# Feed-forward step order moved one pair ahead, with the residual stream in one tile loaded by fewer, larger transfers

A Trainium2 kernel in Tile, reviewed for correctness before it was run.

## The reference

~~~python
import jax, jax.numpy as jnp
from jax import lax
import numpy as np
D_MODEL = 1024
BATCH = 1
SEQ = 512
DEPTH = 2
CHUNK = 64
N_EVEN = (DEPTH + 1) // 2
N_ODD = DEPTH // 2
EPS = 1e-6
ROPE_THETA = 10000.0
GM_GROUPS = 4
GM_GROUP_DIM = 128
GM_WIDTH = GM_GROUPS * GM_GROUP_DIM
GM_BLOCK = 128
MLA_HEADS = 8
MLA_Q_RANK = 384
MLA_KV_RANK = 256
MLA_NOPE = 64
MLA_ROPE = 32
MLA_V = 64
MLA_QK = MLA_NOPE + MLA_ROPE
ATTN_BLOCK = 128
EVEN_IN = 2 * GM_WIDTH + MLA_Q_RANK + MLA_KV_RANK + MLA_ROPE
EVEN_MIX = GM_WIDTH + MLA_HEADS * MLA_V
RET_HEADS = 4
RET_QK = 256
RET_V = 512
ODD_IN = 2 * RET_HEADS * RET_QK + 2 * RET_HEADS * RET_V
ODD_MIX = RET_HEADS * RET_V
D_FF = -(-8 * D_MODEL // (3 * 256)) * 256
kernel_name = "hybrid_gmlp_mla_retention_trunk"
def rmsnorm(x, g):
    xf = x.astype(jnp.float32)
    y = xf * lax.rsqrt(jnp.mean(xf * xf, axis=-1, keepdims=True) + EPS)
    return (y * g.astype(jnp.float32)).astype(x.dtype)
def rope(x, pos):
    half = x.shape[-1] // 2
    inv = ROPE_THETA ** (-jnp.arange(half, dtype=jnp.float32) / half)
    ang = pos.astype(jnp.float32)[:, None] * inv[None, :]
    cos = jnp.cos(ang)[None, :, None, :]
    sin = jnp.sin(ang)[None, :, None, :]
    xf = x.astype(jnp.float32)
    x1, x2 = xf[..., :half], xf[..., half:]
    return jnp.concatenate([x1 * cos - x2 * sin, x2 * cos + x1 * sin], axis=-1).astype(x.dtype)
def spatial_gating(u, v, v_norm, w_s, b_s):
    B, S, _ = u.shape
    n = S // GM_BLOCK
    v = rmsnorm(v.reshape(B, S, GM_GROUPS, GM_GROUP_DIM), v_norm)
    cid = jnp.arange(GM_BLOCK) // CHUNK
    w = jnp.where((cid[None, :] <= cid[:, None])[None], w_s, 0)
    vb = v.reshape(B, n, GM_BLOCK, GM_GROUPS, GM_GROUP_DIM)
    s = jnp.einsum('gts,bnsgc->bntgc', w, vb) + b_s.T[:, :, None]
    ub = u.reshape(B, n, GM_BLOCK, GM_GROUPS, GM_GROUP_DIM)
    return (ub * s).reshape(B, S, GM_WIDTH)
def block_causal_attention(q, k, v):
    S = q.shape[1]
    scale = MLA_QK ** -0.5
    chunk_id = jnp.arange(S) // CHUNK
    outs = []
    for start in range(0, S, ATTN_BLOCK):
        end = start + ATTN_BLOCK
        s = jnp.einsum('bqhd,bkhd->bhqk', q[:, start:end], k[:, :end]).astype(jnp.float32) * scale
        mask = chunk_id[None, :end] <= chunk_id[start:end, None]
        p = jax.nn.softmax(jnp.where(mask, s, -jnp.inf), axis=-1).astype(v.dtype)
        outs.append(jnp.einsum('bhqk,bkhd->bqhd', p, v[:, :end]))
    return jnp.concatenate(outs, axis=1)
def mla(c_q, c_kv, k_pe, q_a_norm, w_uq, kv_a_norm, w_ukv, q_norm, k_norm, pos):
    B, S, _ = c_q.shape
    q = (rmsnorm(c_q, q_a_norm) @ w_uq).reshape(B, S, MLA_HEADS, MLA_QK)
    kv = (rmsnorm(c_kv, kv_a_norm) @ w_ukv).reshape(B, S, MLA_HEADS, MLA_NOPE + MLA_V)
    k = jnp.concatenate([kv[..., :MLA_NOPE],
                         jnp.broadcast_to(k_pe[:, :, None, :], (B, S, MLA_HEADS, MLA_ROPE))], axis=-1)
    v = kv[..., MLA_NOPE:]
    q = rmsnorm(q, q_norm)
    k = rmsnorm(k, k_norm)
    q = jnp.concatenate([q[..., :MLA_NOPE], rope(q[..., MLA_NOPE:], pos)], axis=-1)
    k = jnp.concatenate([k[..., :MLA_NOPE], rope(k[..., MLA_NOPE:], pos)], axis=-1)
    o = block_causal_attention(q, k, v)
    return o.reshape(B, S, MLA_HEADS * MLA_V)
def even_mixer(h, w_in, gm_v_norm, gm_w_s, gm_b_s, q_a_norm, w_uq, kv_a_norm, w_ukv,
               q_norm, k_norm, w_out, pos):
    z = h @ w_in
    o1 = GM_WIDTH
    o2 = 2 * GM_WIDTH
    o3 = o2 + MLA_Q_RANK
    o4 = o3 + MLA_KV_RANK
    u = jax.nn.gelu(z[..., :o1])
    v = jax.nn.gelu(z[..., o1:o2])
    a = spatial_gating(u, v, gm_v_norm, gm_w_s, gm_b_s)
    b = mla(z[..., o2:o3], z[..., o3:o4], z[..., o4:], q_a_norm, w_uq, kv_a_norm, w_ukv,
            q_norm, k_norm, pos)
    return jnp.concatenate([a, b], axis=-1) @ w_out
def retention(q, k, v):
    B, S, H, dk = q.shape
    dv = v.shape[-1]
    n = S // CHUNK
    lg = jnp.log(1.0 - 2.0 ** (-5.0 - jnp.arange(H, dtype=jnp.float32)))
    j = jnp.arange(CHUNK, dtype=jnp.float32)
    diff = j[:, None] - j[None, :]
    dmask = jnp.where(diff >= 0, jnp.exp(lg[:, None, None] * jnp.maximum(diff, 0.0)), 0.0)
    xi = jnp.exp(lg[:, None] * (j + 1.0))[None, :, :, None]
    zeta = jnp.exp(lg[:, None] * (CHUNK - 1.0 - j))[None, :, :, None]
    g_chunk = jnp.exp(lg * CHUNK)[None, :, None, None]
    def to_chunks(t):
        return t.astype(jnp.float32).reshape(B, n, CHUNK, H, -1).transpose(1, 0, 3, 2, 4)
    qc = to_chunks(q)
    kc = to_chunks(k) * (dk ** -0.5)
    vc = to_chunks(v)
    def step(state, inp):
        qi, ki, vi = inp
        a = jnp.einsum('bhjd,bhmd->bhjm', qi, ki) * dmask
        o = jnp.einsum('bhjm,bhme->bhje', a, vi) + jnp.einsum('bhjd,bhde->bhje', qi, state) * xi
        state = state * g_chunk + jnp.einsum('bhmd,bhme->bhde', ki * zeta, vi)
        return state, o
    state0 = jnp.zeros((B, H, dk, dv), jnp.float32)
    _, o = lax.scan(step, state0, (qc, kc, vc))
    return o.transpose(1, 0, 3, 2, 4).reshape(B, S, H, dv)
def odd_mixer(h, w_in, out_norm, w_out, pos):
    B, S, _ = h.shape
    nq = RET_HEADS * RET_QK
    nv = RET_HEADS * RET_V
    z = h @ w_in
    q = rope(z[..., :nq].reshape(B, S, RET_HEADS, RET_QK), pos)
    k = rope(z[..., nq:2 * nq].reshape(B, S, RET_HEADS, RET_QK), pos)
    v = z[..., 2 * nq:2 * nq + nv].reshape(B, S, RET_HEADS, RET_V)
    g = z[..., 2 * nq + nv:]
    o = rmsnorm(retention(q, k, v), out_norm)
    o = o.reshape(B, S, nv).astype(h.dtype) * jax.nn.silu(g)
    return o @ w_out
def swiglu(h, w_gate, w_up, w_down):
    return (jax.nn.silu(h @ w_gate) * (h @ w_up)) @ w_down
def setup_inputs(seed: int = 0) -> dict:
    key = jax.random.key(seed)
    ks = jax.random.split(key, 24)
    f32 = jnp.float32
    def w(k, shape, fan_in):
        return jax.random.normal(k, shape, f32) * (fan_in ** -0.5)
    def gain(k, shape):
        return 1.0 + 0.1 * jax.random.normal(k, shape, f32)
    return {
        "x": jax.random.normal(ks[0], (BATCH, SEQ, D_MODEL), f32),
        "norm_mix": gain(ks[1], (DEPTH, D_MODEL)),
        "norm_ffn": gain(ks[2], (DEPTH, D_MODEL)),
        "even_w_in": w(ks[3], (N_EVEN, D_MODEL, EVEN_IN), D_MODEL),
        "gm_v_norm": gain(ks[4], (N_EVEN, GM_GROUPS, GM_GROUP_DIM)),
        "gm_w_s": w(ks[5], (N_EVEN, GM_GROUPS, GM_BLOCK, GM_BLOCK), GM_BLOCK),
        "gm_b_s": gain(ks[6], (N_EVEN, GM_GROUPS, GM_BLOCK)),
        "mla_q_a_norm": gain(ks[7], (N_EVEN, MLA_Q_RANK)),
        "mla_w_uq": w(ks[8], (N_EVEN, MLA_Q_RANK, MLA_HEADS * MLA_QK), MLA_Q_RANK),
        "mla_kv_a_norm": gain(ks[9], (N_EVEN, MLA_KV_RANK)),
        "mla_w_ukv": w(ks[10], (N_EVEN, MLA_KV_RANK, MLA_HEADS * (MLA_NOPE + MLA_V)), MLA_KV_RANK),
        "mla_q_norm": gain(ks[11], (N_EVEN, MLA_QK)),
        "mla_k_norm": gain(ks[12], (N_EVEN, MLA_QK)),
        "even_w_out": w(ks[13], (N_EVEN, EVEN_MIX, D_MODEL), EVEN_MIX),
        "odd_w_in": w(ks[14], (N_ODD, D_MODEL, ODD_IN), D_MODEL),
        "ret_out_norm": gain(ks[15], (N_ODD, RET_HEADS, RET_V)),
        "odd_w_out": w(ks[16], (N_ODD, ODD_MIX, D_MODEL), ODD_MIX),
        "ffn_w_gate": w(ks[17], (DEPTH, D_MODEL, D_FF), D_MODEL),
        "ffn_w_up": w(ks[18], (DEPTH, D_MODEL, D_FF), D_MODEL),
        "ffn_w_down": w(ks[19], (DEPTH, D_FF, D_MODEL), D_FF),
    }
def reference(x, norm_mix, norm_ffn, even_w_in, gm_v_norm, gm_w_s, gm_b_s,
              mla_q_a_norm, mla_w_uq, mla_kv_a_norm, mla_w_ukv, mla_q_norm, mla_k_norm,
              even_w_out, odd_w_in, ret_out_norm, odd_w_out,
              ffn_w_gate, ffn_w_up, ffn_w_down):
    pos = jnp.arange(x.shape[1])
    for l in range(DEPTH):
        i = l // 2
        h = rmsnorm(x, norm_mix[l])
        if l % 2 == 0:
            mix = even_mixer(h, even_w_in[i], gm_v_norm[i], gm_w_s[i], gm_b_s[i],
                             mla_q_a_norm[i], mla_w_uq[i], mla_kv_a_norm[i], mla_w_ukv[i],
                             mla_q_norm[i], mla_k_norm[i], even_w_out[i], pos)
        else:
            mix = odd_mixer(h, odd_w_in[i], ret_out_norm[i], odd_w_out[i], pos)
        x = x + mix
        h = rmsnorm(x, norm_ffn[l])
        x = x + swiglu(h, ffn_w_gate[l], ffn_w_up[l], ffn_w_down[l])
    return x
_drawn_inputs = setup_inputs
def setup_inputs(seed=0):
    import zlib
    import numpy as np
    out = dict(_drawn_inputs(seed))
    spreads = {}
    factors = {'mla_q_a_norm': 5.007, 'mla_kv_a_norm': 3.423, 'mla_q_norm': 3.027, 'mla_k_norm': 4.822}
    for name, (base, spread) in spreads.items():
        noise = np.random.default_rng([zlib.crc32(name.encode()), seed]).standard_normal(out[name].shape)
        drawn = base * np.exp(spread * noise) if base else spread * noise
        out[name] = __import__('jax').numpy.asarray(drawn.astype(out[name].dtype))
    for name, factor in factors.items():
        out[name] = (out[name] * factor).astype(out[name].dtype)
    return out
~~~

## The kernel before

This version passed the check below.

Parts that the change does not touch are left out, as marked.

~~~python
from contextlib import ExitStack
import numpy as np
import concourse.bass as bass
import concourse.tile as tile
from concourse import mybir
from concourse._compat import with_exitstack
from concourse.masks import make_identity
F32 = mybir.dt.float32
F32R = mybir.dt.float32r
AF = mybir.ActivationFunctionType
ALU = mybir.AluOpType
AX = mybir.AxisListType
P = 128
D = 1024
S = 512
KD = D // P
NT = S // P
EPS = 1e-6
FF = 2816
MF = FF // P
H0 = 8
NOPE = 64
ROPE = 32
QK0 = 96
RH = 4
NEG = -1e30
PAIRS = MF // 2
FF_PARTS = ((0, 4), (4, 8), (8, 11))
def ffn_steps():
    steps = [("whole", 0)]
    for p0, p1 in FF_PARTS:
        for p in range(max(p0, 1), p1):
            if p == 1:
                steps.append(("A11", p))
            steps += [("S1", p), ("S2", p), ("A12", p), ("S3", p)]
            if p + 1 < PAIRS:
                steps.append(("A11", p + 1))
            steps += [("A22", p), ("S4", p)]
        steps.append(("down", (p0, p1)))
    return steps
def tape_spec():
    out = []
    c = lambda a, n: np.arange(a, a + n)
    def load(name, k0, nk, cols, streams=False):
        key = (name, k0, int(cols[0]))
        block = (key, [(name, k0 + k, cols) for k in range(nk)], streams)
        out.append((key, ("load", block), nk, len(cols)))
    for m in range(2):
        load("even_w_in", 0, 8, c(1408 + 128 * m, 128))
    for m in range(3):
        load("even_w_in", 0, 8, c(1024 + 128 * m, 128))
    for k in range(0, 8, 2):
        load("even_w_in", k, 2, c(512, 512), True)
    head = np.arange(8)[:, None] * 128
    load("mla_w_ukv", 0, 2, (head + np.arange(64)[None]).ravel(), True)
    load("mla_w_ukv", 0, 2, (head + 64 + np.arange(64)[None]).ravel(), True)
    for k in range(3):
        load("mla_w_uq", k, 1, c(0, 768), True)
    for m in range(4):
        load("even_w_in", 0, 8, c(128 * m, 128))
    for k in (0, 4):
        for m in range(4):
            load("even_w_out", k, 4, c(256 * m, 256))
    def ffn(layer):
        gate, up, down = (f"ffn_w_{n}{layer}" for n in ("gate", "up", "down"))
        def block(i, j, p):
            cols = c(256 * p + 128 * i, 128)
            pieces = [(w, 2 * k + j, cols) for k in range(KD // 2) for w in (gate, up)]
            return ((gate, p, i, j), pieces, False)
        for name, p in ffn_steps():
            key = (layer, p, name)
            if name == "whole":
                for m in (2 * p, 2 * p + 1):
                    for w in (gate, up):
                        load(w, 0, 8, c(128 * m, 128))
                continue
            if name == "down":
                k0, k1 = 2 * p[0], 2 * p[1]
                for m in range(8):
                    load(down, k0, k1 - k0, c(128 * m, 128))
                continue
            how = {
                "A11": ("load", block(0, 0, p)),
                "A12": ("load", block(0, 1, p)),
                "A22": ("load", block(1, 1, p)),
                "S1": ("sum", block(1, 0, p), block(1, 1, p)),
                "S3": ("sum", block(1, 0, p), block(0, 0, p)),
                "S2": ("add", (layer, p, "A11"), (layer, p, "S1")),
                "S4": ("add", (layer, p, "A12"), (layer, p, "S2")),
            }[name]
            out.append((key, how, KD // 2, 256))
    def odd_out(h):
        for m in range(4):
            load("odd_w_out", 4 * h, 4, c(256 * m, 256))
    ffn(0)
    for h in range(RH):
        for base in (0, 1024):
            for m in range(2):
                load("odd_w_in", 0, 8, c(base + 256 * h + 128 * m, 128))
        for k in range(0, 8, 2):
            load("odd_w_in", k, 2, c(2048 + 512 * h, 512), True)
        for m in range(4):
            load("odd_w_in", 0, 8, c(4096 + 512 * h + 128 * m, 128))
        if h:
            odd_out(h - 1)
# ... lines 106 to 116 left out
CHUNK = 1024
HALF = 256
SHORT = 64
# ... lines 120 to 131 left out
class Tape:
    DEPTH = 4
# ... lines 134 to 140 left out
    def load(self, pieces=1):
# ... lines 142 to 144 left out
        hi = self.parts.tile([P, CHUNK], F32R, name="w_hi")
        lo = self.parts.tile([P, CHUNK], F32R, name="w_lo")
        if how[0] == "add":
            t = self.raws.pop(how[1])
            nc.vector.tensor_tensor(t[:, :w], t[:, :w], self.raws[how[2]][:, :w], op=ALU.add)
        else:
            t = self.raw.tile([P, CHUNK], F32, name="w_raw")
        self.raws[key] = t
        src = []
        if how[0] != "add":
            for b in how[1:]:
                at = self.begin[b[0]]
                src.append(self.wtape[at : at + P * w].rearrange("(p w) -> p w", p=P))
        for i in range(pieces):
            c = slice(i * w // pieces, (i + 1) * w // pieces)
            if src:
                nc.sync.dma_start(out=t[:, c], in_=src[0][:, c])
            for more in src[1:]:
                nc.gpsimd.dma_start(out=t[:, c], in_=more[:, c], accum_op=ALU.add)
            nc.scalar.copy(hi[:, c], t[:, c])
            nc.vector.tensor_tensor(
                lo[:, c], t[:, c], hi[:, c].bitcast(F32), op=ALU.subtract
            )
        view = lambda x: x[:, :w].rearrange("p (k n) -> p k n", k=nk)
        self.made.append((view(hi), view(lo)))
    def next(self):
        if len(self.made) == self.at:
            self.load()
        got = self.made[self.at]
        self.made[self.at] = None
        self.at += 1
        return got
    def ahead(self):
        while len(self.made) < min(self.at + self.DEPTH, len(self.spec)):
            self.load()
@with_exitstack
def trunk_kernel(ctx: ExitStack, tc: tile.TileContext, a: dict, out: bass.AP):
    nc = tc.nc
    const = ctx.enter_context(tc.tile_pool(name="const", bufs=1))
    parts = ctx.enter_context(tc.tile_pool(name="parts", bufs=Tape.DEPTH))
    res = ctx.enter_context(tc.tile_pool(name="res", bufs=1))
    small = ctx.enter_context(tc.tile_pool(name="small", bufs=4))
    norm = ctx.enter_context(tc.tile_pool(name="norm", bufs=1))
    hres = ctx.enter_context(tc.tile_pool(name="hres", bufs=1))
    ps = ctx.enter_context(tc.tile_pool(name="ps", bufs=8, space=bass.MemoryType.PSUM))
    env = {}
    def new_tmp(stack, bufs=2):
        env["tmp"] = stack.enter_context(tc.tile_pool(name="tmp", bufs=bufs, reuse_waits="tile"))
    def tmp(shape, name, **kw):
        return env["tmp"].tile(shape, F32, name=name, **kw)
    def bank(name="bank"):
        return ps.tile([P, S], F32, name=name, tag="bank")
    tape = Tape(nc, parts, a["wtape"])
    def new_raw(stack, bufs):
        tape.raw = stack.enter_context(tc.tile_pool(name="raw", bufs=bufs))
    gains = const.tile([P, 4, KD], F32, name="gains")
    nc.scalar.dma_start(out=gains, in_=a["gains"])
    x = [res.tile([P, S], F32, name=f"x{k}") for k in range(KD)]
    ident = const.tile([P, P], F32, name="ident")
    make_identity(nc, ident)
    ones = const.tile([P, P], F32, name="ones")
    nc.vector.memset(ones, 1.0)
    mhalf = const.tile([P, 1], F32, name="mhalf")
    nc.vector.memset(mhalf, -0.5)
    table = const.tile([P, 1], F32, name="table")
    nc.scalar.activation(table, mhalf, AF.Square)
    warm = bank("warm")
    for _ in range(12):
        nc.tensor.matmul(warm[:, :P], ones, ones, start=True, stop=True)
    def f32(t):
        return t.bitcast(F32)
    def split(dst_hi, dst_lo, src):
        nc.scalar.copy(dst_hi, src)
        nc.vector.tensor_tensor(dst_lo, src, f32(dst_hi), op=ALU.subtract)
    def mm3(acc, stat, mov, start, stop, d=HALF):
        (sh, sl), (mh, ml) = stat, [turns(m, d) for m in mov]
        nc.tensor.matmul(acc, sh, mh, start=start, stop=False)
        nc.tensor.matmul(acc, sh, ml, start=False, stop=False)
        nc.tensor.matmul(acc, sl, mh, start=False, stop=stop)
    def rsqrt(r, v, count):
        nc.vector.tensor_scalar(r, v, 1.0 / count, EPS, op0=ALU.mult, op1=ALU.add)
        half = mhalf[:, None, :].to_broadcast(r.shape) if len(r.shape) == 3 else mhalf.to_broadcast(r.shape)
        nc.gpsimd.tensor_tensor(r, r, half, op=ALU.pow)
    class Norm:
        def __init__(self):
            self.acc = None
        def add(self, t):
            if self.acc is None:
                self.acc = norm.tile([P, S], F32, name="ssum", bufs=2)
                nc.scalar.activation(self.acc, t, AF.Square)
                return
            sq = norm.tile([P, S], F32, name="sq", bufs=2)
            nc.scalar.activation(sq, t, AF.Square)
            nc.vector.tensor_tensor(self.acc, self.acc, sq, op=ALU.add)
        def columns(self, count):
            acc = bank("ps_norm")
            for i in range(NT):
                cols = slice(i * P, (i + 1) * P)
                nc.tensor.transpose(acc[:, cols], self.acc[:, cols], ident)
            self.r = small.tile([P, NT], F32, name="rs_r4")
            nc.vector.tensor_reduce(
                self.r, acc.rearrange("p (i f) -> p i f", i=NT), axis=AX.X, op=ALU.add
            )
            rsqrt(self.r, self.r, count)
        def rows(self, keep, name="R"):
            acc = bank("ps_norm")
            for i in range(NT):
                nc.tensor.matmul(
                    acc[:, i * P : (i + 1) * P],
                    self.r[:, i : i + 1].to_broadcast([P, P]),
                    ident,
                    start=True,
# ... lines 257 to 259 left out
            r = keep.tile([P, S], F32, name=name)
            nc.scalar.copy(r, acc)
            return r
        def kept_columns(self, keep):
            r = keep.tile([P, NT], F32, name="rcol")
            nc.vector.tensor_copy(r, self.r[:, :NT])
            return r
    def h_tiles(k):
        return (
            hres.tile([P, S], F32R, name=f"h_hi{k}"),
            hres.tile([P, S], F32R, name=f"h_lo{k}"),
        )
    def scaled_parts(which, k):
        hi, lo = h_tiles(k)
        g = gains[:, which, k : k + 1]
# ... lines 275 to 279 left out
    def project(h, n=1, name="ps_mm", d=HALF):
        w = [tape.next() for _ in range(n)]
        accs = [bank(name) for _ in range(n)]
        nk = w[0][0].shape[1]
        for k in range(nk):
            for (hi, lo), acc in zip(w, accs):
                mm3(acc, (hi[:, k, :], lo[:, k, :]), h[k], k == 0, k == nk - 1, d)
        tape.ahead()
        return accs[0] if n == 1 else accs
    def project_tokens(h, nchunks, nk, hooks=()):
        accs = [bank("ps_tok") for _ in range(NT)]
        total = nchunks * nk
        for c in range(nchunks):
            hi, lo = tape.next()
            for i in range(NT):
                for k in range(nk):
                    kk = c * nk + k
                    th, tl = h[kk]
                    tok = slice(i * P, (i + 1) * P)
                    mm3(accs[i], (th[:, tok], tl[:, tok]), (hi[:, k, :], lo[:, k, :]), kk == 0, kk == total - 1, SHORT)
            tape.ahead()
            if c < len(hooks):
                hooks[c]()
        return accs
    def residual(k, acc):
        nc.vector.tensor_tensor(plain(x[k]), undone(acc), plain(x[k]), op=ALU.add)
    def out_part(y, between=(), late=True):
        for m in range(0, 4, 2):
            w = [tape.next(), tape.next()]
            accs = [[None, None] for _ in w]
            hook = between[m // 2] if m // 2 < len(between) else None
            def part(j, mm, ks):
                if accs[j][mm] is None:
                    accs[j][mm] = bank("ps_mm")
                hi, lo = w[j]
                cols = slice(mm * P, (mm + 1) * P)
                for k in ks:
                    mm3(accs[j][mm], (hi[:, k, cols], lo[:, k, cols]), y[k], k == 0, k == 3)
            four = [(j, mm) for j in range(2) for mm in range(2)]
            if late and m == 0:
                for j, mm in four[:2]:
                    part(j, mm, range(3))
                if hook:
                    hook()
                for j, mm in four[2:]:
                    part(j, mm, range(3))
            for j, mm in four:
                part(j, mm, [3] if late and m == 0 else range(4))
                if (j, mm) == four[0] and hook and not (late and m == 0):
                    hook()
                if (j, mm) == four[3]:
                    tape.ahead()
                yield 2 * (m + j) + mm, accs[j][mm]
    with ExitStack() as e:
        new_raw(e, 3)
        h = []
        for k in range(KD):
            nc.sync.dma_start(out=x[k], in_=a["xT"][k * P : (k + 1) * P, :])
            if k == 0:
                tape.load(pieces=4)
            h.append(scaled_parts(0, k))
        tape.load(pieces=2)
        tape.ahead()
        new_tmp(e)
        ev = e.enter_context(tc.tile_pool(name="ev", bufs=1, reuse_waits="tile"))
        early = e.enter_context(ExitStack())
        ea = early.enter_context(tc.tile_pool(name="ea", bufs=1, reuse_waits="tile"))
        ea2 = early.enter_context(tc.tile_pool(name="ea2", bufs=2, reuse_waits="tile"))
        ss = Norm()
        for k in range(KD):
            ss.add(x[k])
        vgain = ev.tile([P, 4], F32, name="vgain")
        cgain = ev.tile([P, 5], F32, name="cgain")
        qkg = ev.tile([P, 2, QK0], F32, name="qkg")
        rope0 = ea.tile([P, NT, 2, ROPE], F32, name="rope0")
        nc.gpsimd.dma_start(out=cgain, in_=a["lat_gT"])
        wk = ea.tile([P, KD, ROPE], F32, name="wk")
        nc.gpsimd.dma_start(out=wk, in_=a["kpe_w"])
        nc.gpsimd.dma_start(
            out=qkg, in_=a["qk_g"].rearrange("(o j) f -> o j f", o=1).broadcast_to([P, 2, QK0])
        )
        nc.gpsimd.dma_start(out=rope0, in_=a["rope0"])
        nc.gpsimd.dma_start(out=vgain, in_=a["gm_gT"])
        lat, latp = [], []
        def latent(acc):
            t = ea.tile([P, S], F32, name=f"lat{len(lat)}")
            nc.vector.tensor_tensor(plain(t), undone(acc), plain(R), op=ALU.mult)
            lat.append(t)
            return t
        def latent_parts(j, r):
            t = lat[j]
            hi = ea.tile([P, S], F32R, name=f"lat_hi{j}")
            lo = ea.tile([P, S], F32R, name=f"lat_lo{j}")
            nc.vector.scalar_tensor_tensor(
                t, t, cgain[:, j : j + 1], r, op0=ALU.mult, op1=ALU.mult
            )
            split(hi, lo, t)
            latp.append((hi, lo))
        kv_ss, q_ss = Norm(), Norm()
        accs = [project(h) for _ in range(3)]
        ss.columns(D)
        rcol = ss.kept_columns(ev)
        accs.append(project(h))
        R = ss.rows(norm)
        for acc in accs[:2]:
            kv_ss.add(latent(acc))
        q_ss.add(latent(accs[2]))
        q_ss.add(latent(accs[3]))
        q_ss.add(latent(project(h)))
        nc.vector.tensor_tensor(
            wk, wk, gains[:, 0, :, None].to_broadcast([P, KD, ROPE]), op=ALU.mult
        )
        acc = bank("ps_kpe")
        for k in range(KD):
            c = k % 4 * ROPE
            nc.tensor.matmul(acc[c : c + ROPE, :], wk[:, k, :], x[k], start=(k < 4), stop=(k >= 4))
        kpe_t = ea.tile([P, S], F32, name="kpe_t")
        nc.vector.tensor_tensor(kpe_t, acc, R, op=ALU.mult)
        fold = ea.tile([P, ROPE], F32, name="fold")
        nc.vector.tensor_reduce(
            fold, ident.rearrange("p (c f) -> p f c", f=ROPE), axis=AX.X, op=ALU.add
        )
        ropes = []
        for j in range(2):
            t = rope0 if j == 1 else ea.tile([P, NT, 2, ROPE], F32, name="rope_q")
            g_half = qkg[:, j, NOPE:].rearrange("p (s f) -> p s f", s=2)
            over = lambda v, n: v.to_broadcast([P, NT, n])
            nc.gpsimd.tensor_tensor(t[:, :, 0, :], rope0[:, :, 0, :], over(qkg[:, j, None, NOPE:], ROPE), op=ALU.mult)
            nc.gpsimd.tensor_tensor(t[:, :, 1, :16], rope0[:, :, 1, :16], over(g_half[:, 1, None, :], 16), op=ALU.mult)
            nc.gpsimd.tensor_tensor(t[:, :, 1, 16:], rope0[:, :, 1, 16:], over(g_half[:, 0, None, :], 16), op=ALU.mult)
            ropes.append(t)
        def finish(norm_of, js):
            r = norm_of.rows(ea2, "Rl")
            for j in js:
                latent_parts(j, r)
        def second():
            finish(kv_ss, range(2))
# ... lines 417 to 429 left out
        kpe = ea.tile([P, NT, ROPE], F32, name="kpe")
        nc.vector.tensor_copy(kpe, kpT[:, : NT * ROPE].rearrange("p (i f) -> p i f", i=NT))
        vn = []
        vsum = ev.tile([P, NT, 4], F32, name="vsum")
        for i, acc in enumerate(vacc):
            v = ev.tile([P, 4, P], F32, name=f"vn{i}")
# ... lines 436 to 450 left out
        def head_sums(src, dst, n):
            w = src.shape[1] * n
            sq = ea.tile([P, S], F32, name="sq_heads", bufs=2)
# ... lines 454 to 458 left out
        for i in range(NT):
            s1 = small.tile([P, 1], F32, name="s1")
            junk = tmp([P, ROPE], "junk")
            nc.scalar.activation(junk, kpe[:, i, :], AF.Square, accum_out=s1)
            kr = ea.tile([P, 1, ROPE], F32, name=f"kr{i}")
            rope_heads(kr, kpe[:, i : i + 1, :], ropes[1][:, i], 1)
            k_rope.append((s1, kr))
        for i, acc in enumerate(project_tokens(latp[:2], 1, 2)):
            acc = acc.rearrange("p (h f) -> p h f", h=H0)
            kk = ev.tile([P, H0, QK0], F32, name=f"kk{i}")
            sv = small.tile([P, 8], F32, name="rs_v")
# ... lines 470 to 476 left out
            nc.vector.tensor_copy(kk[:, :, NOPE:], kr.to_broadcast([P, H0, ROPE]))
            nc.gpsimd.tensor_tensor(
                kk, kk, sv[:, :, None].to_broadcast([P, H0, QK0]), op=ALU.mult
            )
            kheads.append(kk)
        vtok = []
        for i, acc in enumerate(project_tokens(latp[:2], 1, 2)):
            t = ev.tile([P, S], F32, name=f"vtok{i}")
            nc.scalar.copy(t, acc)
            vtok.append(t)
        rv = ev.tile([P, NT, 4], F32, name="rv")
        rsqrt(rv, vsum, P)
        for i in range(NT):
            nc.gpsimd.tensor_tensor(
                vn[i], vn[i], rv[:, i, :, None].to_broadcast([P, 4, P]), op=ALU.mult
            )
        qheads, q_accs = [], []
        qsum = ev.tile([P, NT, H0], F32, name="qsum")
        rq = ev.tile([P, NT, H0], F32, name="rq")
        qscale = ev.tile([P, 2, H0, NT], F32, name="qscale")
        w = [tape.next() for _ in range(3)]
        def query_products(i):
            tok = slice(i * P, (i + 1) * P)
# ... lines 500 to 509 left out
        def query_heads(i):
            qq = ev.tile([P, H0, QK0], F32, name=f"qq{i}")
# ... lines 512 to 522 left out
        for i in range(1, NT):
            query_products(i)
            if i == NT - 1:
                tape.ahead()
            query_heads(i - 1)
        query_heads(NT - 1)
        us = []
        def u_tile():
# ... lines 531 to 533 left out
            u = ev.tile([P, S], F32, name=f"u{len(us)}")
# ... lines 535 to 537 left out
        ev2 = e.enter_context(tc.tile_pool(name="ev2", bufs=2, reuse_waits="tile"))
        wsT = ev2.tile([P, 4, P], F32, name="wsT", bufs=1)
        bs = ev2.tile([P, 4, P], F32, name="bs", bufs=1)
        nc.gpsimd.dma_start(out=wsT, in_=a["gm_wT"])
        nc.gpsimd.dma_start(
            out=bs, in_=a["gm_b"].rearrange("(o g) t -> o g t", o=1).broadcast_to([P, 4, P])
        )
# ... lines 545 to 550 left out
        def gate(g, u):
# ... lines 552 to 557 left out
            nc.vector.scalar_tensor_tensor(
                t,
                acc.rearrange("p (i t) -> p i t", i=NT),
                vgain[:, g : g + 1],
                bs[:, None, g, :].to_broadcast([P, NT, P]),
                op0=ALU.mult,
# ... lines 564 to 569 left out
        def transposes(hd):
            got = []
            for src in (qheads, kheads):
# ... lines 573 to 575 left out
                t = ev2.tile([QK0, S], F32, name="qkT", bufs=4)
# ... lines 577 to 579 left out
        def scores(hd):
            qT, kT = qkT.pop(hd)
            mx = small.tile([P, NT], F32, name="mx")
            nm = small.tile([P, NT], F32, name="nm")
            sm = small.tile([P, NT], F32, name="sm")
            ri = small.tile([P, NT], F32, name="ri")
# ... lines 586 to 594 left out
            p = ev2.tile([P, 10 * P], F32, name="prob")
# ... lines 596 to 612 left out
        BLOCKS = [(0, 0), (0, 1), (0, 2), (0, 3), (1, 1), (1, 2), (1, 3), (3, 3), (2, 2), (2, 3)]
        def probs_T(hd):
            p = probs.pop(hd)
            pt = ev2.tile([P, 10 * P], F32, name="pT", bufs=3)
# ... lines 617 to 676 left out
    def ffn(h, ss, which):
        with ExitStack() as e:
            new_raw(e, 7)
            fp = e.enter_context(tc.tile_pool(name="fp", bufs=1, reuse_waits="tile"))
            fp2 = e.enter_context(tc.tile_pool(name="fp2", bufs=2, reuse_waits="tile"))
            q = S // 2
            act = {}
            stands = {n: [] for n in ("A11", "A12", "S4", "S1", "S2", "S3", "A22")}
            def wide():
                return fp2.tile([P, 2 * S], F32, name="J", bufs=4)
            def sums(k):
# ... lines 688 to 702 left out
                hi = fp.tile([P, 4 * q], F32R, name=f"t_hi{k}")
                lo = fp.tile([P, 4 * q], F32R, name=f"t_lo{k}")
                split(hi, lo, t)
                for i, n in enumerate(("S1", "S2", "S3", "A22")):
                    stands[n].append([v[:, i * q : (i + 1) * q] for v in (hi, lo)])
                for n, j, i in (("A11", 0, 0), ("A12", 1, 0), ("S4", 1, 1)):
                    stands[n].append([v[:, i * q : (i + 1) * q] for v in h[2 * k + j]])
            def products(acc, name, start):
                hi, lo = tape.next()
                for k in range(KD // 2):
                    mh, ml = (turns(v, q // 2) for v in stands[name][k])
                    for f in range(2):
                        o = acc[:, f * q : (f + 1) * q]
                        cols = slice(f * P, (f + 1) * P)
                        for n, (s, m) in enumerate(((hi, mh), (hi, ml), (lo, mh))):
                            nc.tensor.matmul(
# ... lines 719 to 721 left out
                                start=start and k + f + n == 0,
                                stop=k == KD // 2 - 1 and n == 2,
                                skip_group_check=True,
                            )
            def finish(m, g, u, own):
                t = fp2.tile([P, S], F32, name="t")
# ... lines 728 to 730 left out
                hi = fp.tile([P, S], F32R, name=f"a_hi{m % 8}")
                lo = fp.tile([P, S], F32R, name=f"a_lo{m % 8}")
# ... lines 733 to 742 left out
                nc.vector.tensor_tensor(side(t, i), side(t, i), in_psum(acc), op=op)
            def down(p0, p1):
                ks = list(range(2 * p0, 2 * p1))
                ks[-2:] = ks[:-3:-1]
                for m in range(0, KD, 2):
                    accs, w = [bank("ps_mm"), bank("ps_mm")], [None, None]
                    def part(j, ks):
                        hi, lo = w[j]
                        for k in ks:
                            i = k - 2 * p0
                            mm3(accs[j], (hi[:, i, :], lo[:, i, :]), act[k], i == 0, k == 2 * p1 - 2)
                    if m == 0:
                        w = [tape.next(), tape.next()]
                        for some in (ks[:-2], ks[-2:]):
                            for j in range(2):
                                part(j, some)
                        tape.ahead()
                    for j in range(2):
                        if m:
                            w[j] = tape.next()
                            part(j, ks)
                            tape.ahead()
                        t = fp2.tile([P, S], F32, name="t")
                        nc.vector.tensor_tensor(plain(t), undone(accs[j]), plain(R), op=ALU.mult)
                        nc.vector.tensor_tensor(x[m + j], x[m + j], t, op=ALU.add)
                        yield m + j
            whole = [project(h, 2)]
            ss.columns(D)
            for k in range(2):
                sums(k)
            whole.append(project(h, 2))
            for k in range(2, 4):
                sums(k)
            own = lambda t: t
            for name, p in ffn_steps():
                if name == "A11":
                    xs, rows = bank("ps_x"), [wide(), None]
                    products(xs, name, True)
                    take(rows[0], 0, xs)
                    following = (xs, rows)
                    if p == 1:
                        R = ss.rows(norm)
                        for m in range(2):
                            finish(m, undone(whole[m][0]), undone(whole[m][1]), plain)
                if name == "S1":
                    xs, rows = following
                    vs = bank("ps_v")
                    products(vs, name, True)
                if name == "S2":
                    products(xs, name, False)
                    take(rows[0], 1, xs)
                if name == "A12":
                    ws = bank("ps_w")
                    products(ws, name, True)
                    add(rows[0], 0, ws)
                if name == "S3":
                    products(xs, name, False)
                    rows[1] = wide()
                    take(rows[1], 1, xs, -1.0)
                    add(rows[1], 1, vs, ALU.subtract)
                    here = (xs, rows)
                if name == "A22":
                    xs, rows = here
                    products(xs, name, False)
                    take(rows[1], 0, xs, -1.0)
                    finish(2 * p + 1, rows[1][:, :S], rows[1][:, S:], own)
                if name == "S4":
                    products(vs, name, False)
                    add(rows[0], 1, vs)
                    finish(2 * p, rows[0][:, :S], rows[0][:, S:], own)
                if name == "down":
                    last = p[1] == PAIRS
                    for m in down(*p):
                        if last:
                            yield m
                elif name != "whole":
                    tape.ahead()
    h = [scaled_parts(2, k) for k in range(KD)]
    h2 = []
    ss2 = None
    for k in ffn(h, ss, 2):
        ss2 = ss2 or Norm()
        h2.append(scaled_parts(1, k))
        ss2.add(x[k])
    h, ss = h2, ss2
    with ExitStack() as e:
        new_raw(e, 3)
        new_tmp(e)
        od = e.enter_context(tc.tile_pool(name="od", bufs=1, reuse_waits="tile"))
        cs = od.tile([P, 2, S], F32, name="cs")
        nc.gpsimd.dma_start(out=cs, in_=a["rope1"])
        decay = od.tile([P, RH, S], F32, name="decay")
        nc.gpsimd.dma_start(out=decay, in_=a["decay"])
        og = od.tile([P, RH, 4], F32, name="og")
        nc.gpsimd.dma_start(out=og, in_=a["ret_gT"])
        def parts_tile(name, n=S):
            return (od.tile([P, n], F32R, name=name + "_hi"), od.tile([P, n], F32R, name=name + "_lo"))
        def rotated(name, accs):
            a1, a2 = (undone(acc) for acc in accs)
            c, s = plain(cs[:, 0, :]), plain(cs[:, 1, :])
            o = [tmp([P, S], "w", bufs=8), tmp([P, S], "w", bufs=8)]
            t = [tmp([P, S], "w", bufs=8), tmp([P, S], "w", bufs=8)]
            nc.vector.tensor_tensor(plain(o[0]), a1, c, op=ALU.mult)
            nc.vector.tensor_tensor(plain(t[1]), a1, s, op=ALU.mult)
            nc.vector.tensor_tensor(plain(t[0]), a2, s, op=ALU.mult)
            nc.vector.tensor_tensor(plain(o[1]), a2, c, op=ALU.mult)
            nc.vector.tensor_tensor(o[0], o[0], t[0], op=ALU.subtract)
            nc.vector.tensor_tensor(o[1], o[1], t[1], op=ALU.add)
            got = []
# ... lines 852 to 857 left out
        for hd in range(RH):
# ... lines 859 to 866 left out
            if hd == 0:
                R = ss.rows(norm)
                R_turns = od.tile([P, S], F32, name="R_turns")
# ... lines 870 to 877 left out
            for i, acc in enumerate(project_tokens(h, 4, 2)):
                if i == NT - 1:
                    v_last = od.tile([P, S], F32, name="v_last")
# ... lines 881 to 892 left out
            att_last = od.tile([P, P], F32, name="att_last")
# ... lines 894 to 916 left out
            for d in range(4):
# ... lines 918 to 920 left out
                g = od.tile([P, S], F32, name=f"g{d}")
# ... lines 922 to 935 left out
            def gated():
                Ro = so.rows(od, "Ro")
                for d in range(4):
                    g = tmp([P, S], "w", bufs=8)
# ... lines 940 to 943 left out
                    split(*p, g)
                    y.append(p)
            if prev is not None:
                hooks = [lambda: so.columns(512), gated] if hd == RH - 1 else []
                for k, acc in out_part(prev, hooks):
                    residual(k, acc)
            prev = y
        ss = Norm()
        h2 = []
        for k, acc in out_part(prev):
            residual(k, acc)
            h2.append(scaled_parts(3, k))
            ss.add(x[k])
    for m in ffn(h2, ss, 3):
        nc.sync.dma_start(out=out[m * P : (m + 1) * P, :], in_=x[m])
def _constants():
    f = np.float32
    def tables(half):
        e = (-np.arange(half, dtype=f) / f(half)).astype(np.float64)
        ang = np.arange(S, dtype=f)[:, None] * (10000.0**e).astype(f)[None]
        ang = ang.astype(np.float64)
        return np.cos(ang).astype(f), np.sin(ang).astype(f)
    c, s = tables(ROPE // 2)
    rope0 = np.stack([np.concatenate([c, c], 1), np.concatenate([-s, s], 1)], 1)
    rope0 = rope0.reshape(NT, P, 2, ROPE).transpose(1, 0, 2, 3)
    c, s = tables(128)
    rope1 = np.stack([c.T, s.T], 1)
    diff = np.arange(S)[None, :] - np.arange(P)[:, None]
    gamma = 1.0 - 2.0 ** (-5.0 - np.arange(RH))
    decay = np.where(diff[:, None, :] >= 0, gamma[None, :, None] ** np.maximum(diff, 0)[:, None, :], 0.0) / 16.0
    return {
        "rope0": np.ascontiguousarray(rope0, f),
        "rope1": np.ascontiguousarray(rope1, f),
        "decay": np.ascontiguousarray(decay, f),
    }
def kernel(**inputs):
    import concourse.bacc as _bacc
    from concourse.bass_utils import run_bass_kernel_spmd as _run
    w = {k: np.asarray(v) for k, v in inputs.items()}
    mats = {k: w[k][0] for k in ("even_w_in", "mla_w_ukv", "mla_w_uq", "even_w_out", "odd_w_in", "odd_w_out")}
    for l in range(2):
        for k in ("ffn_w_gate", "ffn_w_up", "ffn_w_down"):
            mats[f"{k}{l}"] = w[k][l]
    pieces = []
    for (_, block, streams), _ in tape_blocks().values():
        tiles = []
        for name, k, cols in block:
            if streams:
                cols = cols.reshape(-1, 64, 2).transpose(0, 2, 1).ravel()
            tiles.append(mats[name][k * P : (k + 1) * P][:, cols])
        pieces.append(np.concatenate(tiles, 1).ravel())
    col = lambda v: np.asarray(v).reshape(-1, P).T
    arrays = {
        "wtape": np.concatenate(pieces),
        "xT": np.ascontiguousarray(w["x"][0].T),
        "gains": np.stack([col(v) for v in (*w["norm_mix"], *w["norm_ffn"])], 1),
        "gm_wT": w["gm_w_s"][0].transpose(2, 0, 1),
        "gm_b": w["gm_b_s"][0],
        "kpe_w": w["even_w_in"][0][:, 1664:].reshape(KD, P, ROPE).transpose(1, 0, 2),
        "gm_gT": w["gm_v_norm"][0].T,
        "lat_gT": np.concatenate([col(w["mla_kv_a_norm"][0]), col(w["mla_q_a_norm"][0])], 1),
        "qk_g": np.stack([w["mla_q_norm"][0], w["mla_k_norm"][0]]),
        "ret_gT": w["ret_out_norm"][0].reshape(RH, 4, P).transpose(2, 0, 1),
        **_constants(),
    }
    nc = _bacc.Bacc("TRN2", target_bir_lowering=False, num_devices=1)
    feed, aps = {}, {}
    for name, v in arrays.items():
        v = np.ascontiguousarray(v)
        feed[f"in_{name}"] = v
        aps[name] = nc.dram_tensor(f"in_{name}", v.shape, mybir.dt.from_np(v.dtype), kind="ExternalInput").ap()
    o = nc.dram_tensor("out_T", (D, S), F32, kind="ExternalOutput").ap()
    with tile.TileContext(nc) as tc:
        trunk_kernel(tc, aps, o)
    r = _run(nc, [feed], core_ids=[0])
    got = r.results[0]["out_T"]
    return np.ascontiguousarray(got.T).reshape(1, S, D)
~~~

## The change

The feed-forward blocks use a Strassen-like schedule of seven products per pair. The change issues both `A11` and `A12` of the next pair inside the current pair, so the tensor engine has independent work while the dependent sums and evacuations finish. The residual stream becomes one tile, `x_all`, filled from a partition-major input in five transfers instead of eight. Small constant loads move from the gpsimd queue to the sync queue, and the first weight tile is split into two pieces instead of four.

~~~diff
--- before.py
+++ after.py
@@ -26,17 +26,14 @@
 NEG = -1e30
 PAIRS = MF // 2
 FF_PARTS = ((0, 4), (4, 8), (8, 11))
 def ffn_steps():
-    steps = [("whole", 0)]
+    steps = [("whole", 0), ("A11", 1), ("A12", 1)]
     for p0, p1 in FF_PARTS:
         for p in range(max(p0, 1), p1):
-            if p == 1:
-                steps.append(("A11", p))
-            steps += [("S1", p), ("S2", p), ("A12", p), ("S3", p)]
-            if p + 1 < PAIRS:
-                steps.append(("A11", p + 1))
-            steps += [("A22", p), ("S4", p)]
+            following = [(n, p + 1) for n in ("A11", "A12") if p + 1 < PAIRS]
+            steps += [("S1", p), ("S2", p), *following[:1], ("S3", p)]
+            steps += [*following[1:], ("A22", p), ("S4", p)]
         steps.append(("down", (p0, p1)))
     return steps
 def tape_spec():
     out = []
@@ -198,9 +195,10 @@
     def new_raw(stack, bufs):
         tape.raw = stack.enter_context(tc.tile_pool(name="raw", bufs=bufs))
     gains = const.tile([P, 4, KD], F32, name="gains")
     nc.scalar.dma_start(out=gains, in_=a["gains"])
-    x = [res.tile([P, S], F32, name=f"x{k}") for k in range(KD)]
+    x_all = res.tile([P, KD, S], F32, name="x")
+    x = [x_all[:, k, :] for k in range(KD)]
     ident = const.tile([P, P], F32, name="ident")
     make_identity(nc, ident)
     ones = const.tile([P, P], F32, name="ones")
     nc.vector.memset(ones, 1.0)
@@ -332,13 +330,14 @@
                 yield 2 * (m + j) + mm, accs[j][mm]
     with ExitStack() as e:
         new_raw(e, 3)
         h = []
-        for k in range(KD):
-            nc.sync.dma_start(out=x[k], in_=a["xT"][k * P : (k + 1) * P, :])
-            if k == 0:
-                tape.load(pieces=4)
-            h.append(scaled_parts(0, k))
+        for k0, k1 in ((0, 1), (1, 2), (2, 4), (4, 6), (6, 8)):
+            nc.sync.dma_start(out=x_all[:, k0:k1, :], in_=a["xP"][:, k0:k1, :])
+            if k0 == 0:
+                tape.load(pieces=2)
+            for k in range(k0, k1):
+                h.append(scaled_parts(0, k))
         tape.load(pieces=2)
         tape.ahead()
         new_tmp(e)
         ev = e.enter_context(tc.tile_pool(name="ev", bufs=1, reuse_waits="tile"))
@@ -351,16 +350,16 @@
         vgain = ev.tile([P, 4], F32, name="vgain")
         cgain = ev.tile([P, 5], F32, name="cgain")
         qkg = ev.tile([P, 2, QK0], F32, name="qkg")
         rope0 = ea.tile([P, NT, 2, ROPE], F32, name="rope0")
-        nc.gpsimd.dma_start(out=cgain, in_=a["lat_gT"])
+        nc.sync.dma_start(out=cgain, in_=a["lat_gT"])
         wk = ea.tile([P, KD, ROPE], F32, name="wk")
-        nc.gpsimd.dma_start(out=wk, in_=a["kpe_w"])
-        nc.gpsimd.dma_start(
+        nc.sync.dma_start(out=wk, in_=a["kpe_w"])
+        nc.sync.dma_start(
             out=qkg, in_=a["qk_g"].rearrange("(o j) f -> o j f", o=1).broadcast_to([P, 2, QK0])
         )
-        nc.gpsimd.dma_start(out=rope0, in_=a["rope0"])
-        nc.gpsimd.dma_start(out=vgain, in_=a["gm_gT"])
+        nc.sync.dma_start(out=rope0, in_=a["rope0"])
+        nc.sync.dma_start(out=vgain, in_=a["gm_gT"])
         lat, latp = [], []
         def latent(acc):
             t = ea.tile([P, S], F32, name=f"lat{len(lat)}")
             nc.vector.tensor_tensor(plain(t), undone(acc), plain(R), op=ALU.mult)
@@ -793,9 +792,9 @@
                     take(rows[0], 1, xs)
                 if name == "A12":
                     ws = bank("ps_w")
                     products(ws, name, True)
-                    add(rows[0], 0, ws)
+                    add(following[1][0], 0, ws)
                 if name == "S3":
                     products(xs, name, False)
                     rows[1] = wide()
                     take(rows[1], 1, xs, -1.0)
@@ -994,9 +993,9 @@
         pieces.append(np.concatenate(tiles, 1).ravel())
     col = lambda v: np.asarray(v).reshape(-1, P).T
     arrays = {
         "wtape": np.concatenate(pieces),
-        "xT": np.ascontiguousarray(w["x"][0].T),
+        "xP": w["x"][0].T.reshape(KD, P, S).transpose(1, 0, 2),
         "gains": np.stack([col(v) for v in (*w["norm_mix"], *w["norm_ffn"])], 1),
         "gm_wT": w["gm_w_s"][0].transpose(2, 0, 1),
         "gm_b": w["gm_b_s"][0],
         "kpe_w": w["even_w_in"][0][:, 1664:].reshape(KD, P, ROPE).transpose(1, 0, 2),
~~~

## The check

The check is the build for the chip, then a run in the instruction-level simulator with its race detector on. The run must end, and the outputs must be finite and agree with the reference within bounds. The ways it can end:

A. it passes
B. a data race: two accesses to the same memory (SBUF, PSUM or DRAM) that nothing orders, a PSUM bank conflict among them
C. a semaphore race: a wait that different increments can meet, or an increment or clear that is not ordered with a wait and can change what the wait sees
D. deadlock or hang: instructions wait on each other for ever, whether the build finds the cycle, the simulator stops, or the run times out
E. NaN or inf turns up in an output or on the way
F. wrong values: finite, but they differ from the reference by more than the check allows
G. a read of memory that was never written or still holds another tile's data, or an access out of bounds
H. the build refuses the kernel: no space, an operand or instruction that the hardware rules do not allow, or a check of the builder such as low-precision accumulation
I. the chip stops the program with an error

## The review, before the run

**Step order against the consumer's variables (highest risk).** The order for pair p is now S1(p), S2(p), A11(p+1), S3(p), A12(p+1), A22(p), S4(p). The consumer keeps its state in the Python names `xs`, `rows`, `vs`, `following` and `here`.

- A11 runs `xs, rows = bank("ps_x"), [wide(), None]` and then `following = (xs, rows)`.
- S1 restores with `xs, rows = following`.
- S3 restores nothing. It runs `products(xs, name, False)` and only at its end sets `here = (xs, rows)`.

In the old order S3(p) ran before A11(p+1), so `here` saved pair p. Now A11(p+1) rebinds both names first. The trace for p = 1 is:

1. A11(1) and A12(1) write side 0 of J(1). The edit `add(following[1][0], 0, ws)` is correct here and for every later A12.
2. S1(1) binds pair 1, and S2(1) writes side 1 of J(1).
3. A11(2) binds `xs` and `rows` to pair 2 and writes only side 0 of J(2).
4. S3(1) accumulates into pair 2's bank and stores pair 2 in `here`. Its `rows[1]` is a new tile hung on pair 2's list.
5. A12(2) adds to side 0 of J(2).
6. A22(1) takes pair 2 from `here`, accumulates into the same wrong bank and finishes m = 3 from wrong sums.
7. S4(1) runs `add(rows[0], 1, vs)` with `rows[0]` = J(2).

`add` is `tensor_tensor(side(t, i), side(t, i), in_psum(acc), op=op)`, so it reads side 1 of J(2). The only earlier writes to J(2) are to side 0. The write to side 1 is S2(2)'s `take(rows[0], 1, xs)`, two steps later. The framework keeps that program order, so the read meets bytes this tile never wrote.

The same happens for p = 1 to 9. Pair 10 has no following pair and is bound correctly. If the read were tolerated, the values would still be wrong: pair 1's `xs` never receives S3 and A22, and pair 2's bank receives foreign products.

**Raw weight slots (7).** A11(p) and A12(p) stay live until S4(p), because S2 and S4 add in place. A11(p+1), A12(p+1) and a transient S1, S3 or A22 join them, so four or five slots are pinned at once. Slots come from a free pool: the old order already held A11(4) across eight `down` loads. No deadlock.

**Prefetch across pools.** With `DEPTH = 4`, the earlier phase loads exactly the four "whole" tiles. A11(1) and A12(1) still fall in the feed-forward's own pool.

**Tape order.** `tape_spec` and `ffn` both iterate `ffn_steps()`, so each `tape.next()` returns the expected weights.

**J slots (4).** About three are live at once: J(p), J(p+1) and the S3 tile. Safe.

**PSUM banks (8).** At A11(1), four "whole" banks, `xs` and the `rows` bank make six. In steady state there are `xs` for two pairs, `vs` and `ws`. Safe, and accesses to each bank are ordered by tracked dependencies.

**`x_all`.** `xP` is `[P, KD, S]`, and slices `k0:k1` match on both sides and cover 0 to 8 once. `plain` already accepts slices, as in `plain(cs[:, 0, :])`.

**Constant loads on sync.** These are plain fp32 copies, one with a broadcast source. The Trainium skill's DMA page ties only casts and accumulation to gpsimd. The accumulating weight loads remain there.

**Semaphores.** None is written by hand; the framework orders every access.

The place that deserves the least trust is S3, with its `xs` and `rows` taken from whichever step last bound them, and the S4 add that follows from it.

A 2%, B 1%, C 1%, D 3%, E 12%, F 7%, G 69%, H 4%, I 1%.

Forecast: G.

## The result

The version read memory that it had not written, or went out of bounds.

~~~text
RuntimeError: Attempt to read data for sbuf tensor J_2420 (id: 397) accessed memory that's potentially conflicting with
  - J_2247 (line 685, id: 370)
~~~

## The repair

A later version passed the same check. Against the failing version:

~~~diff
--- before.py
+++ after.py
@@ -769,22 +769,21 @@
             ss.columns(D)
             for k in range(2):
                 sums(k)
             whole.append(project(h, 2))
             for k in range(2, 4):
                 sums(k)
             own = lambda t: t
             for name, p in ffn_steps():
                 if name == "A11":
-                    xs, rows = bank("ps_x"), [wide(), None]
-                    products(xs, name, True)
-                    take(rows[0], 0, xs)
-                    following = (xs, rows)
+                    following = (bank("ps_x"), [wide(), None])
+                    products(following[0], name, True)
+                    take(following[1][0], 0, following[0])
                     if p == 1:
                         R = ss.rows(norm)
                         for m in range(2):
                             finish(m, undone(whole[m][0]), undone(whole[m][1]), plain)
                 if name == "S1":
                     xs, rows = following
                     vs = bank("ps_v")
                     products(vs, name, True)
                 if name == "S2":
@@ -793,21 +792,19 @@
                 if name == "A12":
                     ws = bank("ps_w")
                     products(ws, name, True)
                     add(following[1][0], 0, ws)
                 if name == "S3":
                     products(xs, name, False)
                     rows[1] = wide()
                     take(rows[1], 1, xs, -1.0)
                     add(rows[1], 1, vs, ALU.subtract)
-                    here = (xs, rows)
                 if name == "A22":
-                    xs, rows = here
                     products(xs, name, False)
                     take(rows[1], 0, xs, -1.0)
                     finish(2 * p + 1, rows[1][:, :S], rows[1][:, S:], own)
                 if name == "S4":
                     products(vs, name, False)
                     add(rows[0], 1, vs)
                     finish(2 * p, rows[0][:, :S], rows[0][:, S:], own)
                 if name == "down":
                     last = p[1] == PAIRS
~~~

## Which parts matter

Each of these was run through the same check:

- only the part of the repair at lines 778 to 781 (from `xs, rows = bank("ps_x"), [wide(), None]`) of the failing version: passed the check
- only the part of the repair at lines 802 to 804 (from `here = (xs, rows)`) of the failing version: read memory that it had not written, or went out of bounds, as before

## Why

The fault is in the feed-forward loop, in which step last bound the Python names `xs` and `rows`. `A11` runs `xs, rows = bank("ps_x"), [wide(), None]`. `S3` takes whatever those names hold and stores it only at its end with `here = (xs, rows)`.

In the old order `S3` of pair p came before `A11` of pair p+1, so `here` saved pair p. The new `ffn_steps()` puts `*following[:1]`, which is `A11` of p+1, before `("S3", p)`. For p = 1 to 9:

- `S3(p)` accumulates into the bank of pair p+1 and hangs its new `J` tile on that pair's list.
- `A22(p)` restores pair p+1 from `here`.
- `S4(p)` runs `add(rows[0], 1, vs)` on the `J` tile of pair p+1. Only side 0 of that tile has been written, and `S2(p+1)` writes side 1 later.

**The message.** It names two `J` tiles, so the refused bytes lay in a recycled slot of that tag. From `A11(1)` on, the `J` tiles in code order are `A11(1)`, `A11(2)`, `S3(1)`, `A11(3)`, `S3(2)` and so on.

The ids differ by 397 − 370 = 27. The visible allocations from the tile of `S3(1)` to the tile of `A11(3)` come to the same number:

- Tape loads S1(2), A11(3), S3(2), A12(3) and A22(2) make three tiles each, and S2(2) makes two: 17.
- Banks `ps_w`, `ps_v` and `ps_x`: 3.
- Two calls of `finish`, each making `t`, `a_hi` and `a_lo`: 6.
- The `J` tile itself: 1.

The last reader of the `S3(1)` tile is the `finish` in `A22(1)`, so in code order its slot is free when `A11(3)` first writes. The count alone does not settle the read: `S4(1)` comes first, and its `add` already reads side 1 of the `A11(2)` tile, which nothing had written through that tile. The count assumes one id per tile in code order and no tile in the left-out lines, where `sums` makes two `J` tiles per call. Later pairs can give the same distance.

**The repair.** The lines at 778 to 781 remove the fault. `A11` now keeps its bank and list in `following` alone, so `xs` and `rows` change only at `S1`. They stay with pair p through `S2`, `S3`, `A22` and `S4`. The run with only this part passed.

This is a cure and not a silencing. `S3` and `A22` accumulate into the right bank again, `S4` adds to a side that `S2` has written, and the check compares values.

Removing `here = (xs, rows)` and `xs, rows = here` is tidying. With the first part in place they save and restore the same pair. Alone, this part failed as before, because `A11` still rebinds the names ahead of `S3`.

The edit `add(following[1][0], 0, ws)` in the change was right and stays. The single `x_all` tile, the five transfers, the sync-queue loads and the two-piece weight load also stay in the passing version and have nothing to do with the failure.

**Not settled.** `S4(1)` makes the same kind of read on the `A11(2)` tile. It comes ahead of `S4(2)`, so the count above is no ground for taking a later read as the one refused. The values the failing version would have produced were not run.

## On a chip

Yes, it would do harm: `S3` and `A22` would add their products to another pair's partial sum and `S4` would add to stale bytes, so the output would be wrong. By the code nothing here asks for an illegal access, and the Trainium skill's page "PSUM — Partial Sum Buffer" says that a matmul without the first-matmul flag adds where the written bits are set, and that mistakes between accumulation groups give wrong numbers with no error. No run on a chip is shown.

## The review in hindsight

The review forecast G and named the cause exactly. The deciding step was listing which steps rebind `xs` and `rows`, seeing that "S3 restores nothing", and walking the new order until `S4` read a side of `J` that only a later `S2` writes. The partial runs confirm its choice of the `A11` rebinding as the root.

One detail did not reach far enough. It traced p = 1 and said of the bytes read: "They are either fresh memory or leftovers of the even layer's closed pools." The message names an earlier `J` tile. The refused read is the one of p = 1, and the statement about it is wrong: `sums` passes eight `J` tiles through the four slots before `A11(1)`, so the bytes were an earlier `J` tile's.

The trace stopped at the first trip and did not ask what the slots hold on the next one. Under the faulty binding the tile of `S3(1)` has its last reader in `A22(1)`, before `A11(3)` first writes. Carrying the trace through p = 2 would have shown that a `J` slot can be handed on with side 1 still holding the older tile's bytes. The forecast of G does not hang on it, since G covers memory never written as well as another tile's data.

## What to carry to other kernels

When steps of an unrolled schedule are reordered, list for every step which Python names it reads and which step last bound them in the new order. A name saved after use, like `here` at the end of `S3`, protects nothing if another step rebinds it before that use. Let the early step write only its own variable, and bind the working names at one place per pair. Follow the trace past the first trip, because recycled slots can decide which bytes a wrong read meets.
